# A change to a kernel

A Trainium2 kernel in raw Bass. Each change is traced through the code before it is run; then its result is given, and at the end why.

## The inputs

From the reference program:

~~~python
D_MODEL = 1024
BATCH = 1
SEQ = 256
DEPTH = 1
R_HEADS = 8
R_HEAD_DIM = 64
R_WIDTH = R_HEADS * R_HEAD_DIM
DECAY_LORA = 64
ICLR_LORA = 64
GATE_LORA = 160
LNX_EPS = 64e-5
R_COLS = 3 * R_WIDTH + DECAY_LORA + ICLR_LORA + GATE_LORA
N_Q_HEADS = 8
N_KV_HEADS = 2
GQA = N_Q_HEADS // N_KV_HEADS
HEAD_DIM = 64
N_WIDTH = N_Q_HEADS * HEAD_DIM
KV_WIDTH = N_KV_HEADS * HEAD_DIM
N_COLS = N_WIDTH + 6 * KV_WIDTH + 3 * N_Q_HEADS
CMP_BLOCK = 32
CMP_STRIDE = 16
CMP_HIDDEN = 256
SEL_BLOCK = 64
SEL_TOPK = 16
WINDOW = 512
Q_BLOCK = 128
ROPE_THETA = 500000.0
ROT_DIM = HEAD_DIM // 4
IN_COLS = R_COLS + N_COLS
MIX_WIDTH = R_WIDTH + N_WIDTH
D_FF = ((8 * D_MODEL + 3 * 256 - 1) // (3 * 256)) * 256
NORM_EPS = 1e-6
MASK = -1e30
FORCE = 1e6
DEPTH_2 = 2
CTX_LEN = 256
GRID_W = 64
N_MOD = 9
D_FF_2 = 2816
EPS = 1e-6
NEG_INF = -1e30
NA_HEADS = 4
NA_WIN_H_MAX = 8
NA_WIN_W = 16
NA_QCB = 16
NA_KCB = 32
NA_WIDTH = NA_HEADS * HEAD_DIM
POOL_WINDOWS = (2, 4, 8, 16)
POOL_GROUPS = 4
def setup_inputs(seed=0):
    out = dict(first_inputs(seed))
    for name, value in second_inputs(seed + 1).items():
        if name != "x":
            out[name + "_2"] = value
    return out
def setup_inputs(seed=0):
    import zlib
    import numpy as np
    out = dict(_drawn_inputs(seed))
    spreads = {}
    factors = {'norm_mix': 3.406,
     'w2': 3.703,
     'a0': 3.51,
     'k_k': 3.157,
     'lnx_w': 6.706,
     'lnx_b': 8.0,
     'pe_k': 8.0,
     'bk1': 8.0,
     'pe_v': 2.952,
     'bv1': 8.0,
     'norm_ffn': 3.924,
     'na_rpb_2': 8.0,
     'q_norm_g_2': 8.0,
     'k_norm_g_2': 8.0}
    for name, (base, spread) in spreads.items():
        noise = np.random.default_rng([zlib.crc32(name.encode()), seed]).standard_normal(out[name].shape)
        drawn = base * np.exp(spread * noise) if base else spread * noise
        out[name] = __import__('jax').numpy.asarray(drawn.astype(out[name].dtype))
    for name, factor in factors.items():
        out[name] = (out[name] * factor).astype(out[name].dtype)
    return out
~~~

## The kernel

This version passes the check below. Parts that the changes do not touch are left out, as marked.

~~~python
from contextlib import ExitStack
import math
import numpy as np
import concourse.bass as bass
from concourse import mybir
F32 = mybir.dt.float32
F32R = mybir.dt.float32r
I32 = mybir.dt.int32
ALU = mybir.AluOpType
ACT = mybir.ActivationFunctionType
AX_X = mybir.AxisListType.X
P = 128
D = 1024
KT = D // P
S = 256
T2 = 2 * S
FF = 2816
FT = FF // P
FH = FT // 2
R_COLS, N_COLS = 1824, 1304
LAYERS = 2
N_MOD = 9
HD = 64
# ... lines 24 to 29 left out
CH = KT * 2 * P
# ... lines 31 to 39 left out
    at, n = {}, 0
    for name, w in names:
        at[name] = (n, w)
        n += w
    return at, n
def const_array():
    at, n = const_layout()
# ... lines 47 to 103 left out
    for g, w in enumerate((2, 4, 8, 16)):
        lo = np.clip(t - w // 2, 0, S)
        hi = np.clip(t - w // 2 + w, 0, S)
# ... lines 107 to 115 left out
def vec_layout():
    names = [("norm_mix", 8), ("norm_ffn", 8), ("norm_final", 8), ("final_g", 8), ("norm_g", 48),
             ("mu", 15), ("w0", 4), ("a0", 4), ("k_k", 4), ("k_a", 4), ("r_k", 4), ("lnx_w", 4), ("lnx_b", 4),
             ("pe_k", 16), ("pe_v", 16), ("bk1", 2), ("bv1", 2), ("b_ada", 144), ("pool_scale", 4),
             ("q_g", 2), ("k_g", 2), ("c", 16)]
    at, n = {}, 0
    for name, w in names:
        at[name] = (n, w)
# ... lines 124 to 126 left out
VAT, VN = vec_layout()
# ... lines 128 to 131 left out
def one(ap):
    return ap.unsqueeze(1)
def wait(eng, sem, v):
    if not isinstance(v, int) or v > 0:
        eng.wait_ge(sem, v)
def chunk_loop(eng, base, n, body, lead=0, unroll=False):
# ... lines 138 to 141 left out
    if rest > 1:
        with eng.Fori(0, rest) as r:
# ... lines 144 to 149 left out
ADA = N_MOD * KT // 2
BATCHES = [(4, 5, 3), (9, 8, 3), (17, 3, 7)]
# ... lines 152 to 158 stand in the diff
    for first, n, _ in BATCHES:
        a, end = first, first + n
# ... lines 161 to 169 left out
class Product:
    def __init__(self, base, raw0, name, n, kt, mt, tokens, kind, first=0, tile0=0, ada=0, ada_at=(), inner=(0, 0)):
        self.base, self.name, self.n, self.kt, self.mt = base, name, n, kt, mt
        self.tokens, self.kind, self.first = tokens, kind, first
        self.ahead = None
        self.norm = None
# ... lines 176 to 181 stand in the diff
        self.raw0 = raw0
    def ada(self, k):
        return self.ada0 + self.ada_at.index(k)
    def place(self, k):
        return self.raw0 + k + sum(a <= k for a in self.ada_at) + (self.inner[1] if k >= self.inner[0] else 0)
    def loaded(self, k, r=0, back=0):
        x = self.place(k) - back
        return x // RING + r, x % RING
def plan():
    out = []
    n_ada = [0]
    def add(name, n, kt, mt, tokens, kind, first=0, tile0=0, ada_at=(), ):
        base = out[-1].end if out else 0
        raw0 = out[-1].raw0 + out[-1].n + len(out[-1].ada_at) + out[-1].inner[1] if out else 0
        if name == "w_out":
            raw0 += EARLY - AHEAD
            n_ada[0] = EARLY
        out.append(Product(base, raw0, name, n, kt, mt, tokens, kind, first, tile0, n_ada[0], tuple(ada_at),
                           INNER.get(name, (0, 0)) if first == 0 else (0, 0)))
        n_ada[0] += len(ada_at) + out[-1].inner[1]
    def add_gu(name, tokens, half, ada_at=()):
        head = RING if ada_at and half == 0 else 0
        if head:
            add(name, head, KT, 2, tokens, "gu")
        add(name, FH - head, KT, 2, tokens, "gu", half * FH + head, head, ada_at)
    add("w_in", 12, KT, 2, S, "proj1", ada_at=AHEAD_AT)
    add("w_tail", 1, KT, 1, S, "tail1")
    add("w_out", 4, KT, 2, S, "res")
    for half in range(2):
        add_gu("w_gu", S, half)
# ... lines 212 to 224 stand in the diff
        if a.kind != "tail1":
            a.ahead = b
# ... lines 227 to 231 left out
    for p, n in zip(gus, ["ffn", "0.0", "0.2", "1.0", "1.2"]):
        p.norm = n
    for p, n in zip(projs, ["0.1", "1.1"]):
        p.norm = n
    for p, n in zip(downs, ["0.0", "0.1", "1.0", "1.1", "final2"]):
        p.squares = n
# ... lines 238 to 243 stand in the diff
        if pr.name == "w_out":
            out += [(pr.base, a) for a in range(AHEAD, EARLY)]
        for k in range(pr.n):
            if k in pr.ada_at:
                out.append((pr.base + k, pr.ada(k)))
# ... lines 249 to 252 left out
def program(nc, dram, out):
    ctx = ExitStack()
    cursor = [16512]
    def place(name, shape, dt, off=None):
        n = int(np.prod(shape[1:])) * 4
        if off is None:
            off = cursor[0]
            cursor[0] += (n + 31) // 32 * 32
        return nc.alloc_sbuf_tensor_at(name, shape, dt, offset=off)
    def sem(name):
        return ctx.enter_context(nc.semaphore(name))
# ... lines 264 to 268 left out
    ff_hi = place("ff_hi", [P, FH, T2], F32R)
    ff_lo = place("ff_lo", [P, FH, T2], F32R)
    raw = [place(f"raw{i}", [P, CH], F32) for i in range(RING)]
# ... lines 272 to 275 left out
    vecs = place("vecs_sb", [P, VN], F32)
    at_mats = cursor[0]
    mats = place("mats_sb", [P, MN], F32)
    mod = place("mod", [P, LAYERS, N_MOD * KT, 2], F32)
    mod_tiles = mod[:].rearrange("p l j w -> p (l j) w")
    gmod = place("gmod", [P, LAYERS, 3, KT, 2], F32)
    half_gate = place("half_gate", [P, LAYERS, 2, KT, 2], F32)
    silu_c = place("silu_c", [P, KT, 32], F32)
# ... lines 284 to 305 left out
    psum = ctx.enter_context(nc.psum_tensor("ps", [P, 8, 512], F32))
    ps = [psum[:, i, :] for i in range(8)]
    def con(name, lo=0, hi=None):
        o, w = CAT[name]
        return consts[:, o + lo:o + (w if hi is None else hi)]
    def vcol(name, i=0, n=1, rows=slice(0, P)):
        o = VAT[name][0] + i
        return vecs[rows, o:o + n]
# ... lines 314 to 317 left out
    landed = [sem(f"landed{i}") for i in range(RING)]
    hi_ready = sem("hi_ready")
    lo_ready = sem("lo_ready")
# ... lines 321 to 347 left out
    dve_step = sem("dve_step")
    direct_landed = [sem(f"direct_landed{i}") for i in range(2)]
    direct_mult = sem("direct_mult")
# ... lines 351 to 356 stand in the diff
    lead_ready = sem("lead_ready")
    lead_used = sem("lead_used")
    shift_ready = sem("shift_ready")
    lift_mult = sem("lift_mult")
# ... lines 361 to 365 left out
    products = plan()
# ... lines 367 to 369 left out
    for pr in products:
# ... lines 371 to 382 left out
    norms = {"mix": (0, S), "ffn": (1, S)}
    for l in range(LAYERS):
# ... lines 385 to 388 left out
    def split_hi(act, c, at, slot, size):
        turn, b = at
        act.wait_ge(landed[b], 16 * (turn + 1))
        wait(act, chunk_mult, c - RING + 1)
        nc.scalar.activation(w_hi[slot][:, 0:size], raw[b][:, 0:size], ACT.Copy).then_inc(hi_ready, 1)
    def split_lo(dve, c, at, slot, size, cols=None, done=None):
        turn, b = at
        dve.wait_ge(hi_ready, c + 1)
        cols = slice(0, size) if cols is None else cols
        nc.vector.tensor_tensor(w_lo[slot][:, cols], raw[b][:, cols], w_hi[slot][:, cols].bitcast(F32),
                                ALU.subtract).then_inc(lo_ready if done is None else done, 1)
    def multiply(pe, pr, c, slot, banks, lhs, rhs, start=True, stop=True, before=None):
        pe.wait_ge(lo_ready, c + 1)
        wait(pe, chunk_drained, c - RING + 1)
# ... lines 403 to 422 left out
    def multiply_ada_part(pe, at, b, part, size):
        turn, slot = at
        pe.wait_ge(landed[slot], 16 * (turn + 1))
        n = KT // size
        for i in range(n):
            k = n * part + i
            w = raw[slot][:].rearrange("p (c k m f) -> p c k m f", c=size, m=2, f=P)[:, :, i]
            for g in range(4):
                c = slice(32 * g, 32 * (g + 1))
                last = nc.tensor.matmul(b[c].rearrange("p (c m f) -> p c m f", c=size, m=2), silu_c[:, k, :], w[:, :, :, c],
                                        start=k == 0, stop=k == KT - 1, tile_position=(0, 32 * g),
                                        skip_group_check=True)
        last.then_inc(ada_mult, 1)
    def multiply_ada(pe, at, b):
        turn, slot = at
        pe.wait_ge(landed[slot], 16 * (turn + 1))
        for k in range(KT):
            w = raw[slot][:, k * 2 * P:(k + 1) * 2 * P].rearrange("p (m f) -> p m f", m=2)
            for g in range(4):
                c = slice(32 * g, 32 * (g + 1))
                last = nc.tensor.matmul(b[c].rearrange("p (m f) -> p m f", m=2), silu_c[:, k, :], w[:, :, c],
                                        start=k == 0, stop=k == KT - 1, tile_position=(0, 32 * g))
        last.then_inc(ada_mult, 1)
    def multiply_shift(pe, pr):
        turn, slot = pr.loaded(0)
        pe.wait_ge(shift_ready, lifted(pr.norm) + 1)
        pe.wait_ge(landed[slot], 16 * (turn + 1))
        for k in range(KT):
            w = raw[slot][:].rearrange("p (m k f) -> p m k f", m=2, f=P)[:, :, k, :] if pr.kind == "gu" \
                else raw[slot][:, k * 2 * P:(k + 1) * 2 * P].rearrange("p (m f) -> p m f", m=2)
            for g in range(4):
                c = slice(32 * g, 32 * (g + 1))
                last = nc.tensor.matmul(ps[7][c, P:P + 64].rearrange("p (m f) -> p m f", m=2), shift_c[:, k, :],
                                        w[:, :, c], start=k == 0, stop=k == KT - 1, tile_position=(0, 32 * g))
# ... lines 457 to 463 stand in the diff
        dve.wait_ge(ada_turned, turned[0])
        to = 2 * a
        nc.vector.tensor_tensor(mod_tiles[:, bass.ds(to, 2 * n), :],
                                turn.rearrange("p (j f) -> p j f", f=32)[:, :, 0:2],
                                vecs[:, bass.ds(VAT["b_ada"][0] + to, 2 * n)].unsqueeze(2)
                                .to_broadcast([P, 2 * n, 2]), ALU.add).then_inc(ada_drained, n)
    early = [AHEAD]
    early_at = next(pr.raw0 for pr in products if pr.name == "w_out") - EARLY
# ... lines 472 to 483 left out
    def drain_shift(dve, key, step):
        dve.wait_ge(lift_mult, lifted(key) + 1)
# ... lines 486 to 491 left out
    def early_drain(dve, q):
        a, n, bk = BATCHES[q]
# ... lines 494 to 499 stand in the diff
    def inner_drain(dve, l, o):
        pr = inners[l]
        drain_ada(dve, pr.ada0 + 2 * o, 2, ps[6 + o % 2][:, S:S + P])
    inners = {"first" if p.name == "w_out" else int(p.name[-1]): p for p in products
# ... lines 504 to 509 left out
    def tokens_of(pr, i):
        if pr.kind == "proj2" and pr.name != "w_in_0" and IN2[i] not in (1, 2, 6):
# ... lines 512 to 515 left out
    def pe_lead(pe, pr, hooks):
# ... lines 517 to 520 left out
        pe.wait_ge(lo_ready, c + 1)
        wait(pe, chunk_drained, c - RING + 1)
        for k in range(KT):
            for hook in hooks.get(k, ()):
# ... lines 525 to 536 left out
    def pe_second_chunk(pe, pr, lhs):
        c = pr.base + 1
        n = tokens_of(pr, 1)
        pe.wait_ge(lo_ready, c + 1)
        wait(pe, chunk_drained, c - RING + 1)
# ... lines 542 to 554 left out
    def pe_third_by_halves(pe, pr, lhs):
        c = pr.base + 2
        pe.wait_ge(lo_ready, c + 1)
        wait(pe, chunk_drained, c - RING + 1)
# ... lines 559 to 569 left out
    def pe_product(pe, pr):
# ... lines 571 to 580 left out
        first = 0
# ... lines 582 to 588 left out
        elif pr.norm is not None:
# ... lines 590 to 592 left out
            else:
                pe.wait_ge(lo_ready, pr.base + 2)
            wait(pe, chunk_drained, pr.base)
            serial = units_before(pr.norm)
            nh = len(halves(pr.norm))
            for i, ks in [(i, [k]) for k in range(HEAD_K) for i in (0, 1)] + [(2, range(HEAD_K))] \
                    + [(i, range(HEAD_K, KT)) for i in range(RING)]:
                if i == 2 and ks[0] == 0:
                    pe.wait_ge(lo_ready, pr.base + RING)
# ... lines 602 to 633 left out
                pe_mixed(pe, attend_key(pr), k)
        def body(c, slot, k, r, before=None):
            if pr.kind == "proj1":
# ... lines 637 to 643 stand in the diff
            multiply(pe, pr, c, slot, [bank(slot, m, t) for m in range(pr.mt)], lhs, rhs, before=before)
        if pr.kind in ("down", "res"):
            body(pr.base, pr.base % RING, 0, 0, last_tile if pr.kind == "down" else mixed_tile)
            first = 1
        chunk_loop(pe, pr.base + first, pr.n - first, body, unroll=bool(pr.ada_at) or pr.kind == "proj1")
    def second_steps(pr, split, evac, hook, early=lambda: None):
        for i in range(pr.n):
            nxt = RING if i == 0 else i + 1
            if nxt < pr.n and (i == 0 or nxt > RING):
                split(pr.base + nxt, pr.loaded(nxt), (pr.base + nxt) % RING, pr.size)
            q = i - (pr.n - 2)
            if q >= 0:
                split(pr.end + q, pr.ahead.loaded(q), (pr.end + q) % RING, pr.ahead.size)
            if i == pr.n - 1:
                early()
            evac(pr.base + i, (pr.base + i) % RING, i)
            hook(i)
# ... lines 661 to 667 stand in the diff
            behind, at = (pr, pr.loaded(RING)) if pr.n > RING else (pr.ahead, pr.ahead.loaded(0))
            split(pr.base + RING, at, pr.base % RING, behind.size)
            for i in range(head):
                c = pr.base + i
                evac(c, c % RING, i)
            if pr.n == RING:
                return
        elif not chained:
            split(pr.base, pr.loaded(0), pr.base % RING, pr.size)
        soon = pr.squares is not None and pr.tokens == S and pr.ahead is not None
        if soon and hi:
            if pr.name == "w_out":
                split(pr.base + 1, pr.loaded(1), (pr.base + 1) % RING, pr.size)
            for i in range(pr.n):
                split(*two_behind(pr, i))
# ... lines 683 to 698 stand in the diff
                split(c + 1, pr.ahead.loaded(0), (c + 1) % RING, pr.ahead.size)
# ... lines 700 to 705 stand in the diff
            lead=0 if pr.norm is None else RING, unroll=context_ahead(pr, 0))
        for i in (pr.n - 2, pr.n - 1):
            body(pr.base + i, (pr.base + i) % RING, i, two_behind(pr, i))
    def staged_two_ahead(eng, pr, split, evac, hi=False):
        def body(c, slot, k, r):
            split(c + 2, pr.loaded(k + 2, r), (slot + 2) % RING, pr.size)
            evac(c, slot, k + RING * r)
        chunk_loop(eng, pr.base, pr.n - 2, body, unroll=leads(pr.squares) or context_ahead(pr, 0))
        ahead = [] if pr.ahead is None else [0, 1]
        if pr.squares == "0.0" and not hi:
            ahead.remove(1)
        for i in (pr.n - 2, pr.n - 1):
            c = pr.base + i
            while ahead and (hi or i == pr.n - 2 + ahead[0]):
                q = ahead.pop(0)
                split(pr.end + q, pr.ahead.loaded(q), (pr.end + q) % RING, pr.ahead.size)
            evac(c, c % RING, i)
# ... lines 723 to 727 left out
    chained = {pr.base: (n > 0 and products[n - 1].ahead is pr) or pr.name == "w_out" for n, pr in enumerate(products)}
    def attend_key(pr):
        return "first" if pr.name == "w_out" else int(pr.name[-1])
    def act_product(act, pr):
        t = pr.tokens
        def split(c, at, slot, size):
            split_hi(act, c, at, slot, size)
        def evac(c, slot, i):
            if pr.squares is not None:
                for m in range(pr.mt):
                    if m < pr.mt - 1 and isinstance(i, int) and i == pr.n - 1:
                        act.wait_ge(res_drained, ress.index(pr) + 1)
# ... lines 740 to 743 left out
                    wait(act, sq_added, added_before(pr.squares) + q - RING + 1)
# ... lines 745 to 764 left out
            if pr.kind == "proj2" and i == 0:
                n = tokens_of(pr, 0)
                for m in range(2):
                    act.wait_ge(scaled_ready, 2 * scaled_keys.index(pr.norm) + m + 1)
# ... lines 769 to 787 left out
            elif leads(pr.norm) and isinstance(i, int) and i == 0:
                act.wait_ge(scaled_ready, 2 * scaled_keys.index(pr.norm) + 1)
# ... lines 790 to 817 left out
    def add_square(dve, key, q, b, t):
        dve.wait_ge(sq_ready, KT * norm_serial(key) + q + 1)
        wait(dve, sq_added, added_before(key) + q)
        nc.vector.tensor_tensor(silu_g[:, 0:t], silu_g[:, 0:t], b[:, 0:t], ALU.add).then_inc(sq_added, 1)
    def dve_product(dve, pr, step, gate=None):
        t = pr.tokens
        def split(c, at, slot, size):
# ... lines 825 to 844 left out
        def evac(c, slot, i):
            first_lead = leads(pr.norm) and isinstance(i, int) and i == 0
            if pr.kind == "gu":
# ... lines 848 to 851 left out
                if first_lead:
                    up = gu[(slot + 2) % RING]
                    dve.wait_ge(scaled_ready, 2 * scaled_keys.index(pr.norm) + 2)
# ... lines 855 to 867 left out
            if pr.kind == "proj2" and i == 0:
# ... lines 869 to 871 left out
                dve.wait_ge(scaled_ready, 2 * scaled_keys.index(pr.norm) + 2)
# ... lines 873 to 879 left out
            for m in range(pr.mt):
# ... lines 881 to 910 left out
                if m < pr.mt - 1 and pr.squares is not None and isinstance(i, int) and i == pr.n - 1:
                    last.then_inc(res_drained, 1)
            last.then_inc(chunk_drained, 1)
            if pr.inner[1] and pr.kind == "res" and i == 1:
# ... lines 915 to 917 left out
                if key != "first":
                    dve_mods(dve, step, key, (2,))
# ... lines 920 to 922 left out
            if pr.squares is not None and not (isinstance(i, int) and i == pr.n - 1):
# ... lines 924 to 935 left out
        if pr.kind == "proj2":
            second_steps(pr, split, evac, lambda i: dve_second(dve, int(pr.name[-1]), i, step),
                         lambda: dve_early(dve, int(pr.name[-1]), step))
            return
        if pr.squares is not None:
# ... lines 941 to 944 left out
        if whole(pr):
            staged_whole(dve, pr, evac_whole)
# ... lines 947 to 953 stand in the diff
    def sq_cols(pr):
        return T2 if pr.squares == "0.0" else pr.tokens
    def summed_last(key):
        return 1 if key == "mix" else 0 if leads(key) else squared[key].mt
    def added_before(key):
        return sum(KT - summed_last(k) for k in list(norms)[:norm_serial(key)])
    def spreads_before(key):
        return sum(norms[k][1] // S + (k == "ffn") - (k == "0.0") for k in list(norms)[:norm_serial(key)])
    def columns(key):
        return {"ffn": 4, "0.0": 2}.get(key, norms[key][1] // P)
# ... lines 964 to 967 left out
    def norm_serial(key, a=False):
        keys = a_norms if a else list(norms)
        return keys.index(key)
    def units_before(key):
        return sum(KT * len(halves(k)) for k in a_norms[:a_norms.index(key)] if not whole_key(k))
    def gain(key, k, w):
        if "." not in key:
            name, i = {"mix": ("norm_mix", k), "ffn": ("norm_ffn", k), "final2": ("final_g", k)}[key]
# ... lines 976 to 987 left out
    feeds = {pr.norm: pr for pr in products if pr.norm is not None}
# ... lines 989 to 1004 left out
        if pr.squares in ("0.2", "1.2") and i < 2:
# ... lines 1006 to 1015 left out
        first, second = lead_tiles(key)
# ... lines 1017 to 1041 left out
    def copy_shift(dve, key):
        wait(dve, lift_mult, lifted(key))
# ... lines 1044 to 1076 left out
        pr = feeds.get(key)
# ... lines 1078 to 1081 left out
    def act_norm(act, key):
        n = norm_serial(key)
        left = splits_left(key)
        if key == "mix":
            for k in range(KT):
                wait(act, sq_added, k - RING + 1)
# ... lines 1088 to 1095 left out
        for c, at, slot, size in left[1:-1] if key == "mix" else left:
# ... lines 1097 to 1102 left out
        for k, parts in unit_order(key):
            if leads(key) and key not in after_res:
                if k < KT - 1:
                    act.wait_ge(lead_used, (KT - 1) * lead_keys.index(key) + k + 1)
# ... lines 1107 to 1118 left out
    def pe_norm(pe, key):
        n, t = norm_serial(key), norms[key][1]
        mean = con("ones")[:, 0:1]
        if key in alone:
            pr = alone[key]
            pe.wait_ge(ada_drained, pr.ada0)
# ... lines 1125 to 1168 left out
    def dve_norm(dve, key, step):
# ... lines 1170 to 1245 left out
        if leads(key):
            if key in alone:
                dve.wait_ge(ada_drained, alone[key].ada0 + 1)
# ... lines 1249 to 1272 left out
    def dve_mods(dve, step, l, ns):
        dve.wait_ge(ada_drained, ADA * l + 12 * (ns[-1] + 1))
        for n in ns:
            g = vcol("norm_g", (3 * l + n) * KT, KT).unsqueeze(2).to_broadcast([P, KT, 2])
            j = (3 * n + 1) * KT
            last = nc.vector.scalar_tensor_tensor(gmod[:, l, n], mod[:, l, j:j + KT, :], 1.0, g, ALU.add, ALU.mult)
            if l == 0 and n == 0:
                step(last)
                nc.vector.tensor_tensor(first_gain[:], gmod[:, 0, 0, :, 0], vcol("norm_final", 0, KT), ALU.mult)
        for i, j in enumerate((2, 8)):
            if 3 * ns[0] > j or j > 3 * ns[-1] + 2:
                continue
            last = nc.vector.tensor_scalar(half_gate[:, l, i], mod[:, l, j * KT:(j + 1) * KT, :], 0.5, None,
                                           ALU.mult)
        step(last)
# ... lines 1288 to 1299 left out
    hc = place("hc", [P, 4, 2 * NCMP], F32)
    kc = place("kc", [P, 2 * NCMP], F32)
    vct = place("vct", [P, 2, HD], F32)
# ... lines 1303 to 1308 stand in the diff
    lift = place("lift", [P, 2, 2], F32)
    lifts = [place(f"lifts{i}", [P, 2], F32) for i in range(RING)]
    def slot4(name, i, shape=(P, 4, S)):
# ... lines 1312 to 1513 left out
    def pe_ahead(pe, k):
        if k == 3:
            pe.wait_ge(silu_c_ready, 1)
        elif k == 4:
            pe.wait_ge(ada_drained, 1)
# ... lines 1519 to 1534 left out
        elif k == 11:
            pe.wait_ge(rw_dve, RD["kinv"])
            pe.wait_ge(ada_drained, AHEAD)
# ... lines 1538 to 1591 left out
    def dve_rwkv(dve, step):
# ... lines 1593 to 1633 left out
        def upper(i):
            V.tensor_tensor(a16[i][:], bank_pair(4 * i)[:, :, 0, :], bc(con("m16"), 8), ALU.mult).then_inc(rw_dve, 1)
        def outside(i):
            V.tensor_tensor(aoff[i][:], bank_pair(4 * i)[:, :, 0, :], bc(con("moff"), 8), ALU.mult)
            V.tensor_tensor(rb[i][:], bank_pair(4 * i)[:, :, 1, :], bc(con("m_u"), 8), ALU.mult).then_inc(rw_dve, 1)
# ... lines 1639 to 1644 left out
        for i in range(2):
# ... lines 1646 to 1648 left out
            V.tensor_tensor(rk[i][:], x2[:, :, 1, :], bc(con("m_u"), 8), ALU.mult).then_inc(rw_dve, 1)
        for i in range(2):
            dve.wait_ge(rw_dve, RD[f"a16.{i}"])
            V.tensor_tensor(tinv[i][:], a16[i][:], bc(con("ident64"), 8), ALU.add).then_inc(rw_dve, 1)
# ... lines 1653 to 1668 left out
        for i in range(2):
            for c in range(2):
                s = 2 * i + c
                rows = slice(c * HD, (c + 1) * HD)
                dve.wait_ge(rw_pe, RP[f"u.{s}"])
                dve.wait_ge(rw_dve, RD[f"qv.{i}"])
                V.tensor_tensor(ut[i][rows].rearrange("p (b m) t -> p b (m t)", b=2), psum[rows, UB:UB + 2, 0:256],
                                qq[i][rows].rearrange("p (b m) t -> p b (m t)", b=2), ALU.add).then_inc(rw_dve, 1)
# ... lines 1677 to 1784 left out
    def pe_rwkv(pe):
# ... lines 1786 to 1822 left out
        pe.wait_ge(ada_drained, BATCHES[1][0])
        half = [slice(0, HD), slice(HD, P)]
# ... lines 1825 to 1909 left out
        def outputs(i):
            for c in range(2):
                for m in range(4):
                    for par in range(2):
                        j = 4 * par + m
                        o = ps[4 + 2 * i + c][half[par], m * CHUNK:(m + 1) * CHUNK]
                        M(o, v_tok[half[c], i, tok_cols(j)], rk[i][half[c], j, :], start=m == 0, stop=False,
                          skip_group_check=True)
                        last = M(o, ut[i][half[c], j, :], rb[i][half[c], j, :], start=False, stop=False,
                                 skip_group_check=True)
# ... lines 1920 to 2010 left out
                j.col, j.tile, j.tok = i * P, 4 + m, mixed_at("first")
# ... lines 2012 to 2052 left out
        slot = (score_slot(key) + j % 2) % RING
# ... lines 2054 to 2058 left out
    def pe_scores(pe, key, t):
        _, jobs, j0 = stage_of[key]
        j, x = j0 + t, jobs[t]
        wait(pe, at_exp, j - 1)
# ... lines 2063 to 2076 left out
    def pe_attend(pe, key):
# ... lines 2078 to 2081 left out
        def turn(j, x):
            for par in range(2):
                pe.wait_ge(at_norm, 2 * j + par + 1)
                wait(pe, at_pt, 2 * (j - 1) + par + 1)
# ... lines 2086 to 2089 left out
        def pv(j, x):
            shared = j - j0 < inners[key].inner[1]
            pe.wait_ge(at_pt, 2 * j + 2)
            if j % 2 == 0:
                wait(pe, at_olo, j // 2 - 1)
# ... lines 2095 to 2100 left out
            if x.cmp is not None:
                for par in range(2):
                    last = nc.tensor.matmul(o[HALF[par]], x.cmp[par][0], x.cmp[par][1], start=False, stop=True,
                                            skip_group_check=shared)
            last.then_inc(at_pv, 1)
        n = len(jobs)
        for t in range(n + 3):
# ... lines 2108 to 2111 left out
            if 3 <= t < inners[key].inner[1] + 3:
# ... lines 2113 to 2115 left out
                if key == "first" and t == 5:
                    pe.wait_ge(ada_drained, EARLY)
                if t % 2:
                    wait(pe, at_olo, (j0 + t - 3) // 2 - 1)
# ... lines 2120 to 2124 left out
    def act_attend(act, key):
        _, jobs, j0 = stage_of[key]
        n = len(jobs)
        def exps(t, par):
# ... lines 2129 to 2131 left out
            wait(act, at_trans, 2 * (j - 2) + par + 1)
# ... lines 2133 to 2140 left out
        def turned(t, par):
            j, x = j0 + t, jobs[t]
            act.wait_ge(at_trans, 2 * j + par + 1)
            if par == 0:
                wait(act, at_pv, j - 1)
# ... lines 2146 to 2168 left out
    def dve_max(dve, key, t, step):
# ... lines 2170 to 2174 left out
        if x.scaled:
            wait(dve, at_exp, j - 1)
# ... lines 2177 to 2213 left out
        first = EARLY_JOBS
# ... lines 2215 to 2259 left out
    def pe_first(pe):
        nc.tensor.matmul(ps[1][:, S:S + 2 * NCMP], con("rot1"), kc[:], start=True, stop=True).then_inc(pr_pe, 1)
# ... lines 2262 to 2275 left out
        for hh in range(8):
            par, g = hh % 2, hh // 4
            rows = slice(par * HD, (par + 1) * HD)
# ... lines 2279 to 2290 left out
        pe.wait_ge(ada_drained, BATCHES[2][0])
# ... lines 2292 to 2305 left out
    def act_first(act):
        nc.scalar.activation(unit_r[:], con("ident"), ACT.Copy).then_inc(ahead_ready, 1)
        nc.scalar.activation(ahead_r[:], con("causal"), ACT.Copy, scale=1 / SCALE).then_inc(ahead_ready, 1)
# ... lines 2309 to 2325 left out
    def dve_first(dve, step):
# ... lines 2327 to 2351 left out
        V.tensor_tensor(cs[:], cs[:], cmx[:].unsqueeze(2).to_broadcast([P, 16, NCMP]), ALU.subtract).then_inc(pr_dve, 1)
# ... lines 2353 to 2368 left out
        V.tensor_tensor(cs[:], cs[:], cfac[:].unsqueeze(2).to_broadcast([P, 16, NCMP]), ALU.mult).then_inc(pr_dve, 1)
# ... lines 2370 to 2400 left out
    def pe_second(pe, pr, i, m):
# ... lines 2402 to 2405 left out
        def turn(tile, b):
# ... lines 2407 to 2416 left out
        elif (i, m) == (4, 0):
# ... lines 2418 to 2426 left out
            M(ps[6][:, 0:S], con("rot2"), p2[:, 12, 0:S], start=False, stop=True,
              skip_group_check=True).then_inc(pr_pe, 1)
# ... lines 2429 to 2474 left out
        for at, v, b in ((4, 2, 7), (5, 0, 7), (6, 1, 6)):
# ... lines 2476 to 2539 left out
    def load_bias(eng, l):
        for q in range(4):
            for i in range(2):
                for r in range(2):
# ... lines 2544 to 2546 left out
                    eng.dma_start(dst, src).then_inc(nb_loaded, 16)
# ... lines 2548 to 2563 left out
    def pool_mix(pool, l):
        G = nc.gpsimd
        def pstep(ins):
            pool_count[0] += 1
            ins.then_inc(pool_step, 1)
            pool.wait_ge(pool_step, pool_count[0])
        for w in range(2 if l == 0 else 1):
# ... lines 2571 to 2575 left out
            inv = con("pool_inv").rearrange("p (a b) -> p a b", a=2)
            for n, (d0, d1) in enumerate(((1, 0), (1, 1), (2, 2), (4, 4))):
                lo, hi = 8, S + 24
                a, b = pu[n % 2], pu[1 - n % 2]
                pstep(G.tensor_tensor(b[:, :, lo:hi], a[:, :, lo - d0:hi - d0], a[:, :, lo + d1:hi + d1], ALU.add))
                rows = slice((n % 2) * HD, (n % 2 + 1) * HD)
                pstep(G.tensor_tensor(dst[n // 2][rows], b[rows, n // 2, 16:16 + S], inv[rows, n // 2, :], ALU.mult))
# ... lines 2583 to 2586 left out
    flow = []
    todo = list(products)
    def take(n):
        return [("product", todo.pop(0)) for _ in range(n)]
    def take_ffn():
        n = 1
        while n < len(todo) and todo[n].norm is None and todo[n].kind in ("gu", "down"):
            n += 1
# ... lines 2595 to 2608 stand in the diff
    def _(sp):
        sp.dma_start(h[:, :, 0:S], dram["x"][:, :, 0:S]).then_inc(x_loaded, 16)
        sp.dma_start(vecs[:], dram["vecs"]).then_inc(consts_loaded, 16)
        sp.dma_start(consts[:, 0:2 * P], dram["consts"][:, 0:2 * P]).then_inc(consts_loaded, 16)
        def load_ada(sp, b, a, part, size):
            if size == 1:
                sp.dma_start(raw[b][:], dram["w_ada"][a]).then_inc(landed[b], 16)
                return
            n = KT // size * 2 * P
            src = dram["w_ada"][a - part:a - part + size].rearrange("c p x -> p c x")
# ... lines 2619 to 2625 stand in the diff
                x = pr.place(k) - back - RING
                if x >= 0:
                    for s, v in freed_by[x]:
                        sp.wait_ge(s, v + RING * r)
            def load(c, slot, k, r, pr=pr):
                i = k + RING * r
                if k == pr.inner[0]:
                    for a in range(pr.inner[1]):
                        free(k, r, pr.inner[1] - a)
                        b = pr.loaded(k, r, pr.inner[1] - a)[1]
                        load_ada(sp, b, pr.ada0 + a, a % 2, min(pr.inner[1], 2))
                if k in pr.ada_at:
                    free(k, r, 1)
                    b = pr.loaded(k, r, 1)[1]
                    sp.dma_start(raw[b][:], dram["w_ada"][pr.ada(k)]).then_inc(landed[b], 16)
                free(k, r, 0)
                b = pr.loaded(k, r)[1]
                sp.dma_start(raw[b][:, 0:pr.size], source(pr, i)).then_inc(landed[b], 16)
                if isinstance(c, int) and c == RING - 1:
                    sp.dma_start(pos_i[:], dram["positions"].to_broadcast([P, S])).then_inc(pos_loaded, 16)
# ... lines 2646 to 2653 left out
            if pr.name == "w_out":
                for a in range(AHEAD, EARLY):
# ... lines 2656 to 2658 left out
                    for s, v in freed_by[x - RING]:
# ... lines 2660 to 2662 left out
            chunk_loop(sp, pr.base, pr.n, load, 2 * RING if pr.inner[1] or leads(pr.norm) else RING, bool(pr.ada_at) or pr.kind in ("proj1", "proj2"))
# ... lines 2664 to 2693 left out
    def _(act):
# ... lines 2695 to 2699 left out
        for kind, x in flow:
# ... lines 2701 to 2716 left out
    def _(dve):
        made = [0]
        def step(ins):
            made[0] += 1
            ins.then_inc(dve_step, 1)
            dve.wait_ge(dve_step, made[0])
        for i, v in enumerate((1e-6, 64e-5, 1e-6 * 2.0 ** -20)):
            last = nc.vector.memset(eps[:, i:i + 1], v)
        step(last)
        nc.vector.memset(silu_c[:], 0.0).then_inc(silu_c_cleared, 1)
        dve.wait_ge(consts_loaded, 32)
        dve.wait_ge(x_loaded, 16)
        for kind, x in flow:
            if kind == "norm":
                if x == "0.0":
# ... lines 2732 to 2738 left out
            elif kind == "product":
# ... lines 2740 to 2746 left out
                elif x.name in ("w_out_0", "w_out_1"):
                    l = int(x.name[-1])
                    gate = lambda j, w, l=l: mod[:, l, bass.ds(5 * KT + j, 1), w:w + 1].rearrange("p a b -> p (a b)")
                dve_product(dve, x, step, gate)
# ... lines 2751 to 2758 stand in the diff
            elif kind == "attend":
                dve_attend(dve, x, step)
def kernel(**inputs):
# ... lines 2762 to 2770 left out
    def ffn(gate, up):
        return _np.concatenate([chunks(gate, P), chunks(up, P)], axis=2)
    def down(w):
        return _np.concatenate([chunks(w[:FH * P], P), chunks(w[FH * P:], P)], axis=0)
    w_in = g["w_in"][0]
    tail = _np.zeros((D, P), w_in.dtype)
# ... lines 2777 to 2779 left out
    def put(name, a, o=0, rows=P):
        vec[:rows, VAT[name][0] + o:VAT[name][0] + o + a.shape[1]] = a
# ... lines 2782 to 2790 left out
    put("b_ada", cols(g["b_ada_2"]))
# ... lines 2792 to 2843 left out
~~~

## The check

Each version is built for the chip and then run in the instruction-level simulator with its race detector on. The run must end, and the outputs must be finite and agree with the reference within bounds. A version can fail by a data race, a semaphore race, a deadlock, NaN or inf, wrong values, a read of memory that it has not written, or a refusal by the build. The simulator fills memory that was never written with NaN and refuses most reads of bytes that still belong to an earlier tile.

## Change 1, to the kernel above

~~~diff
--- before.py
+++ after.py
@@ -152,7 +152,7 @@
 EARLY = 20
 AHEAD_AT = (3, 8, 9, 10)
 AHEAD = len(AHEAD_AT)
-INNER = {"w_out": (1, 8), "w_out_0": (2, 24), "w_out_1": (2, 10), "w_gu": (2, 1), "w_gu1_0": (2, 1), "w_in_0": (2, 1),
+INNER = {"w_out": (1, 8), "w_out_0": (2, 16), "w_out_1": (2, 4), "w_gu": (2, 1), "w_gu1_0": (2, 1), "w_in_0": (2, 1),
          "w_gu2_0": (2, 1), "w_gu1_1": (2, 1), "w_in_1": (2, 1)}
 def groups():
     out = {}
@@ -176,6 +176,7 @@
         self.squares = None
         self.tile0 = tile0
         self.ada0, self.ada_at = ada, ada_at
+        self.summed = bool(ada_at) and name in ("w_gu2_0", "w_gu1_1")
         self.inner = inner
         self.size = kt * mt * P
         self.end = base + n
@@ -212,13 +213,13 @@
         add("w_dn", KT, FH, 1, S, "down", half * KT)
     for l in range(LAYERS):
         for half in range(2):
-            add_gu(f"w_gu1_{l}", T2, half, range(4) if l == 0 and half == 0 else ())
+            add_gu(f"w_gu1_{l}", T2, half, range(4) if l == 0 and half == 0 else range(2, FH) if l and half else ())
             add(f"w_dn1_{l}", KT, FH, 1, T2, "down", half * KT)
         add(f"w_in_{l}", 7, KT, 2, T2, "proj2")
         t = T2 if l == 0 else S
         add(f"w_out_{l}", 4, KT, 2, t, "res")
         for half in range(2):
-            add_gu(f"w_gu2_{l}", t, half)
+            add_gu(f"w_gu2_{l}", t, half, range(2, FH, 2) if l == 0 and half else ())
             add(f"w_dn2_{l}", KT, FH, 1, t, "down", half * KT)
     assert n_ada[0] == LAYERS * ADA
     for a, b in zip(out, out[1:]):
@@ -238,6 +239,14 @@
     for p, n in zip(ress, ["ffn", "0.2", "1.2"]):
         p.squares = n
     return out
+SUMMED = [pr.ada(k) for pr in plan() if pr.summed for k in pr.ada_at]
+ONE_ROW = ADA + 5 * KT // 2
+def rows_of(a):
+    return 1 if a >= ONE_ROW else 2
+def rows_before(a):
+    return KT * sum(rows_of(b) for b in SUMMED if b < a)
+def multiplied(a):
+    return a - sum(b < a for b in SUMMED)
 def load_order(products):
     out = []
     for pr in products:
@@ -351,6 +360,8 @@
     silu_c_ready = sem("silu_c_ready")
     silu_c_cleared = sem("silu_c_cleared")
     ada_mult = sem("ada_mult")
+    row_step = sem("row_step")
+    row_folded = sem("row_folded")
     ada_drained = sem("ada_drained")
     ada_turned = sem("ada_turned")
     lead_hi_ready = sem("lead_hi_ready")
@@ -457,7 +468,7 @@
         last.then_inc(lift_mult, 1)
     turned = [0]
     def drain_ada(dve, a, n, b, turn=None):
-        dve.wait_ge(ada_mult, a + n)
+        dve.wait_ge(ada_mult, multiplied(a + n))
         turned[0] += 1
         turn = rt[:, 0:64 * n] if turn is None else turn
         nc.vector.transpose(turn, b).then_inc(ada_turned, 1)
@@ -494,6 +505,45 @@
         drain_ada(dve, a, n, ps[bk][:, 0:64 * n])
     def stream_drain(dve, a):
         drain_ada(dve, a, 1, ps[6][:, 0:64], flat(mx[:])[:, 0:64])
+    def rows_due(pr, k):
+        return [j for j in pr.ada_at if j - 2 + rows_of(pr.ada(j)) == k]
+    def dve_rows(dve, pr, k):
+        a, (turn, slot) = pr.ada(k), pr.loaded(k, 0, 1)
+        dve.wait_ge(landed[slot], 16 * (turn + 1))
+        wait(dve, row_folded, SUMMED.index(a))
+        n = rows_before(a)
+        w_t = raw[slot][:].rearrange("p (k f) -> p k f", f=2 * P)
+        for i in range(KT):
+            for w in range(rows_of(a)):
+                c = silu_c[:, i, w:w + 1]
+                if i == 0:
+                    ins = nc.vector.tensor_scalar(row_sum[:, w, :], w_t[:, i, :], c, None, ALU.mult)
+                else:
+                    dve.wait_ge(row_step, n + 1 - rows_of(a))
+                    ins = nc.vector.scalar_tensor_tensor(row_sum[:, w, :], w_t[:, i, :], c, row_sum[:, w, :], ALU.mult,
+                                                         ALU.add)
+                ins.then_inc(row_step, 1)
+                n += 1
+    def fold_rows(pe, pr, k):
+        for j in rows_due(pr, k):
+            a = pr.ada(j)
+            pe.wait_ge(row_step, rows_before(a + 1))
+            pe.wait_ge(ada_drained, a)
+            for m in range(2):
+                for w in range(rows_of(a)):
+                    last = nc.tensor.matmul(ps[6][:, 2 * m + w:2 * m + w + 1], row_sum[:, w, m * P:(m + 1) * P],
+                                            con("ones")[:, 0:1], start=m == 0 and w == 0, stop=True,
+                                            skip_group_check=True)
+            last.then_inc(row_folded, 1)
+    def dve_rows_end(dve, pr, k):
+        for j in rows_due(pr, k):
+            a = pr.ada(j)
+            dve.wait_ge(row_folded, SUMMED.index(a) + 1)
+            n = rows_of(a)
+            nc.vector.scalar_tensor_tensor(mod_tiles[:, 2 * a:2 * a + 2, 0:n],
+                                           ps[6][:, 0:4].rearrange("p (m w) -> p m w", m=2)[:, :, 0:n], float(D),
+                                           vecs[:, VAT["b_ada"][0] + 2 * a:VAT["b_ada"][0] + 2 * a + 2].unsqueeze(2)
+                                           .to_broadcast([P, 2, n]), ALU.mult, ALU.add).then_inc(ada_drained, 1)
     def inner_ada(pe, l, a):
         pr = inners[l]
         multiply_ada_part(pe, pr.loaded(pr.inner[0], 0, pr.inner[1] - a), ps[6 + a // 2 % 2][:, S:S + P], a % 2, 2)
@@ -637,7 +687,9 @@
                 pe_ahead(pe, first + k)
             if first + k == pr.n - 1 and isinstance(c, int) and leads(pr.squares) and "." in pr.squares:
                 multiply_shift(pe, feeds[pr.squares])
-            if first + k in pr.ada_at:
+            if pr.summed:
+                fold_rows(pe, pr, first + k)
+            elif first + k in pr.ada_at:
                 pe.wait_ge(ada_drained, pr.ada(first + k))
                 wait(pe, chunk_drained, c - RING + 1)
                 multiply_ada(pe, pr.loaded(first + k, 0, 1), ps[6][:, 0:64])
@@ -661,7 +713,7 @@
     def two_behind(pr, i):
         at, q = (pr, i + 2) if i + 2 < pr.n else (pr.ahead, i + 2 - pr.n)
         return pr.base + i + 2, at.loaded(q), (pr.base + i + 2) % RING, at.size
-    def staged(eng, pr, split, evac, chained, evac_ada=None, hi=False):
+    def staged(eng, pr, split, evac, chained, evac_ada=None, hi=False, rows=None, rows_end=None):
         head = 0
         if pr.norm is not None:
             head = RING
@@ -683,16 +735,20 @@
                 evac(pr.base + i, (pr.base + i) % RING, i)
             return
         def body(c, slot, k, r):
-            if head + k in pr.ada_at and evac_ada is not None:
+            if head + k in pr.ada_at and evac_ada is not None and not pr.summed:
                 evac_ada(pr.ada(head + k))
             if k or pr.name not in ("w_out_0", "w_out_1"):
                 split(c + 1, pr.loaded(head + k + 1, r), (slot + 1) % RING, pr.size)
             if soon and k == pr.n - 2:
                 split(c + 2, pr.ahead.loaded(0), (slot + 2) % RING, pr.ahead.size)
+            if pr.summed and rows is not None and head + k + 2 in pr.ada_at:
+                rows(pr, head + k + 2)
             evac(c, slot, head + k + RING * r)
+            if pr.summed and rows is not None:
+                rows_end(pr, head + k)
         chunk_loop(eng, pr.base + head, pr.n - 1 - head, body, unroll=bool(pr.ada_at) or leads(pr.squares) or context_ahead(pr, 0) or pr.kind == "proj1")
         c = pr.end - 1
-        if pr.n - 1 in pr.ada_at and evac_ada is not None:
+        if pr.n - 1 in pr.ada_at and evac_ada is not None and not pr.summed:
             evac_ada(pr.ada(pr.n - 1))
         if pr.ahead is not None:
             if not soon:
@@ -700,6 +756,8 @@
             if pr.ahead.norm and not soon:
                 split(c + 2, pr.ahead.loaded(1), (c + 2) % RING, pr.ahead.size)
         evac(c, c % RING, pr.n - 1)
+        if pr.summed and rows is not None:
+            rows_end(pr, pr.n - 1)
     def staged_whole(eng, pr, body):
         chunk_loop(eng, pr.base, pr.n - 2, lambda c, slot, k, r: body(
             c, slot, k + RING * r, (c + 2, pr.loaded(k + 2, r), (slot + 2) % RING, pr.size)),
@@ -947,7 +1005,8 @@
         elif two_ahead(pr):
             staged_two_ahead(dve, pr, split, evac)
         else:
-            staged(dve, pr, split, evac, chained[pr.base], lambda a: stream_drain(dve, a))
+            staged(dve, pr, split, evac, chained[pr.base], lambda a: stream_drain(dve, a),
+                   rows=lambda x, k: dve_rows(dve, x, k), rows_end=lambda x, k: dve_rows_end(dve, x, k))
     squared = {pr.squares: pr for pr in products if pr.squares is not None}
     ress = [pr for pr in products if pr.kind == "res"]
     projs = [pr for pr in products if pr.kind == "proj2"]
@@ -1303,6 +1362,7 @@
     at_rope = cursor[0]
     cos1 = place("cos1", [P, S], F32)
     sin1 = place("sin1", [P, S], F32)
+    row_sum = place("row_sum", [P, 2, 2 * P], F32, at_rope)
     at_pos = cursor[0]
     pos_i = place("pos_i", [P, S], I32)
     shift_c = place("shift_c", [P, KT, 32], F32, at_pos)
@@ -2595,14 +2655,15 @@
         return take(n)
     flow += [("norm", "mix")] + take(2) + [("rwkv", None), ("first", None), ("attend", "first")]
     def with_mods(steps, l):
-        at = 2 if l == 0 else 1
+        at = 2 if l[0] == 0 else 1
         return steps[:-at] + [("mods", l)] + steps[-at:]
-    flow += take(1) + [("norm", "ffn")] + with_mods(take_ffn(), 0)
+    flow += take(1) + [("norm", "ffn")] + with_mods(take_ffn(), (0, (0, 1)))
     for l in range(LAYERS):
-        flow += [("norm", f"{l}.0")] + take_ffn() + [("norm", f"{l}.1")] + take(1)
+        flow += [("norm", f"{l}.0")] + (with_mods(take_ffn(), (l, (1,))) if l else take_ffn())
+        flow += [("norm", f"{l}.1")] + take(1)
         flow += [("attend", l)]
         flow += take(1) + [("norm", f"{l}.2")]
-        flow += with_mods(take_ffn(), l + 1) if l + 1 < LAYERS else take_ffn()
+        flow += with_mods(take_ffn(), (l + 1, (0,))) if l + 1 < LAYERS else take_ffn()
     flow += [("norm", "final2")]
     block = ctx.enter_context(nc.Block())
     @block.sync
@@ -2619,7 +2680,7 @@
             sp.dma_start(raw[b][:].rearrange("p (c x) -> p c x", c=size),
                          src[:, :, n * part:n * (part + 1)]).then_inc(landed[b], 16)
         lifts = {pr.base: lifted(key) + 1 for key, pr in feeds.items() if "." in key}
-        freed_by = [[(ada_mult, ada + 1)] if ada >= 0 else [(lo_ready, c + 1)] + [(lift_mult, lifts.get(c))] * (c in lifts)
+        freed_by = [[(row_step, rows_before(ada + 1))] if ada in SUMMED else [(ada_mult, multiplied(ada + 1))] if ada >= 0 else [(lo_ready, c + 1)] + [(lift_mult, lifts.get(c))] * (c in lifts)
                     for c, ada in load_order(products)]
         for pr in products:
             def free(k, r, back, pr=pr):
@@ -2751,8 +2812,8 @@
             elif kind == "rwkv":
                 dve_rwkv(dve, step)
             elif kind == "mods":
-                dve_mods(dve, step, x, (0, 1))
-                if x == 0:
+                dve_mods(dve, step, *x)
+                if x[0] == 0:
                     copy_shift(dve, "0.0")
             elif kind == "first":
                 dve_first(dve, step)
~~~

### Trace

1. Hunks in order.
   - `INNER` drops `w_out_0` from 24 to 16 and `w_out_1` from 10 to 4.
   - `Product` gains `summed`.
   - `plan` gives `ada_at` to the second halves of `w_gu2_0` and `w_gu1_1`.
   - New `SUMMED`, `ONE_ROW`, `rows_of`, `rows_before`, `multiplied`.
   - New semaphores `row_step` and `row_folded`; `drain_ada` now waits on `multiplied(a + n)`.
   - New `dve_rows`, `fold_rows` (bank 6, columns 0:4) and `dve_rows_end` (writes `mod_tiles`).
   - The PE body and `staged` call them.
   - `row_sum` is placed at `at_rope`.
   - `with_mods` takes tuples, splitting layer 1's mods into (0,) and (1,).
   - `freed_by` uses `row_step` for summed tiles.

2. Does the ada count still close? `ADA` = 36, so the total must be 72, and `FH` = 11. `w_out` starts at 20 and adds 8 (28). `w_gu` gives 29, `w_gu1_0` 30 then 34, `w_in_0` 35, `w_out_0` 51, `w_gu2_0` first half 52. Its second half uses `range(2, 11, 2)`, five tiles, giving 57. `w_gu1_1` first half gives 58 and its second half `range(2, 11)` adds nine, giving 67. `w_in_1` gives 68 and `w_out_1` 72. The assertion holds.

3. Which tiles are summed, and with how many rows? `SUMMED` = 52..56 and 58..66. `ONE_ROW` = 36 + 20 = 56. Tiles 52..55 have two rows; 56 and 58..66 have one. `rows_before(56)` is 64, `rows_before(57)` is 72, and the last total is 144.

4. Is the `row_step` chain ordered? For two rows, at count n, the previous write of the same row is n-2, and the wait is n+1-2 = n-1, which covers it. For one row the wait is n, which covers n-1. The first write of a tile waits `row_folded` for the earlier fold, and that fold waited for all earlier sums. One engine increments each semaphore. This closes.

5. Can PE and DVE block each other? In `w_gu2_0`, DVE chunk 0 sums tile 52 (j=2). PE folds it before multiplying chunk 2, and DVE adds it to `mod` after evacuating chunk 2. DVE at chunk 2 sums tile 53 after `row_folded >= 1`; PE needs only chunks 0 and 1 evacuated and `ada_drained >= 52` from the first half. At the end, tile 56 (j=10) is summed at chunk 8 after fold 55 at PE chunk 8, folded at chunk 9 and drained at chunk 9. In `w_gu1_1`, j=2 is summed at 0 and folded at 1; j=10 is summed at 8 and folded at 9. No cycle appears.

6. Do raw loads reach in time? RING is taken as 3, from six gu banks. In `w_gu1_1` the order is c0, c1, A2, c2, A3, c3, A4. A3 reuses c1, whose split is in DVE chunk 0. c3 reuses A2, summed in chunk 0. A4 reuses c2, split in chunk 1. Each predecessor comes earlier on DVE than its consumer. `freed_by` waits for `rows_before(ada + 1)`, meaning the whole tile. Both consumers wait the landing semaphore.

7. Is the fold's arithmetic right? `w_t` is `p (k f)`, matching `multiply_ada`'s k slices. `row_sum[:, w, 128 columns]` as stationary and one ones-column give [128,1]. The `float(D)` factor pairs with a mean vector, named `mean = con("ones")[:, 0:1]`. Only the first matmul has `start`, clearing the bank's written bits. The Trainium skill (PSUM) states that a matmul without the first flag overwrites where the bit is clear, so the other columns are right. All operands are F32, and DVE reads one PSUM tensor.

8. Can bank 6 collide? `fold_rows` waits `ada_drained >= a`, so DVE's preceding read is complete, and DVE waits `row_folded`. The gu products use the other banks for six outputs. Whether an omitted norm line touches bank 6 here is not shown.

9. Is `row_sum` clear of live data? It covers 2048 bytes, exactly `cos1` plus `sin1` at 1024 each. Their writers belong to the first model. Any other users of `at_rope` would stand in omitted lines, so this remains unresolved without evidence of a fault.

10. Are the mods called late enough? (1,(0,)) waits 48, reached at `w_out_0` (51). (1,(1,)) waits 60 and runs before the last `w_dn1_1`, after `w_gu1_1` has reached 67. It reads chunk 4, j 32..39, tiles 52..55, all two-row. `w_out_1`'s (2,) waits 72. No count is unreachable.

11. Who writes the second column of `mod` for one-row tiles? Originally `drain_ada` writes `turn...[:, :, 0:2]`, both columns. Now `dve_rows_end` writes `mod_tiles[:, 2 * a:2 * a + 2, 0:n]` with n = 1. So for tiles 58..66, layer 1 j = 44..61, column 1 loses its only printed writer; tile 56 likewise loses j = 40, 41.

12. Is that column read? `dve_mods(dve, step, 1, (2,))` runs from `w_out_1`. With n = 2, j = 7 * 8 = 56, and `mod[:, l, j:j + KT, :]` takes j 56..63 with both columns. These are tiles 64..67. Tiles 64, 65 and 66 are one-row; 67 comes from `w_in_1` with both. Hence j 56..61, column 1, is read with no printed write. `half_gate` for j 64..71 reads tiles 68..71, drained by `inner_drain` with both columns, so that part is sound.

13. Could an earlier write cover those bytes? `mod` has its own cursor slot, with no offset. The printed clears are `eps` and `silu_c`; the diff adds none for `mod`. In the old code `ada_drained` reaching 72 meant every element written, so a clear had no purpose. A clear in an omitted line is possible but nothing printed shows one. Column 1 of `gmod` is probably not consumed for S tokens, so final values could be finite, but the instruction itself takes in unwritten bytes on every schedule.

14. Weighing: the sum, fold and ring protocols close. The deciding place is `gmod[:, 1, 2]`, which reads the column that `0:n` leaves unwritten. This is forecast to surface as a never-written read, with NaN as its visible form; a pass needs an unseen clear of `mod` or tolerance of an unused NaN.

Verdict before the run: it reads memory that it has not written, or goes out of bounds (chance of passing: 30 in 100).

### Result

The version read memory that it had not written, or went out of bounds.

~~~text
RuntimeError: Attempt to read data for sbuf tensor mod_66 (id: 23) accessed memory that's partially uninitialized
~~~

## Trying a fix

Steps 11 and 12 found this. The message's `mod` is the tile whose layer 1 column 1 stays unwritten for one-row tiles 56 and 58 to 66; `mod_66` and id 23 are labels, and no instruction is named. A start-up clear covers every reader.

~~~diff
--- before.py
+++ after.py
@@ -2782,4 +2782,5 @@
             ins.then_inc(dve_step, 1)
             dve.wait_ge(dve_step, made[0])
+        nc.vector.memset(mod_tiles[:, 2 * ONE_ROW:2 * LAYERS * ADA, 1:2], 0.0)
         for i, v in enumerate((1e-6, 64e-5, 1e-6 * 2.0 ** -20)):
             last = nc.vector.memset(eps[:, i:i + 1], v)
~~~

The memset fills column 1 of `mod_tiles` entries 112 to 143 before any drain, and the following `step(last)` orders it ahead of later vector writes and reads. Tiles drained with both columns overwrite the zeros. Layer 1's last stages use S tokens, so column 1 should be unused and finite. No space or semaphore count changes. The remaining risk is a fault hidden behind this one, such as a `row_sum` overlap or a bank 6 clash in omitted lines. Chance of passing: 77 in 100.

The patched version passed the check.

The run confirms that the start-up clear of column 1 ends the refusal and that outputs agree; no chip ran it. It only quiets the check: apart from zeros in place of unwritten bytes, the program appears to compute the same outputs. No part of the change is given up. Narrowing the `(2,)` read in `dve_mods` to column 0 might serve too, if no omitted line reads the other column.

## Why change 1 failed

The deciding rule is that no vector instruction may read unwritten bytes, even where its result is unused; it comes from the check. Before the change, `drain_ada` wrote both columns (`[:, :, 0:2]`), which protected the two-column reads. The zeros are no modulation. If no omitted line uses that column for layer 1's S tokens, a chip would put stale values only into unused columns, so only the checker would object.

The trace in hindsight. Steps 11 and 12 decided it: the `0:n` write against the two-column read of j = 56..63. The tile, j, ada and row counts recount correctly.

Step 5 is false in "PE needs only chunks 0 and 1 evacuated". The fold before chunk 2 waits `row_step` >= 16 and `ada_drained` >= 52. With RING = 3, chunk 1's own wait is `chunk_drained` >= base - 1, so no chunk of this product need be evacuated. Its finding of no cycle stands. Step 14's "NaN as its visible form" did not hold either: the simulator refused the read itself.

RING = 3 in steps 5 and 6, the content of "ones" in step 7, other users of bank 6 in step 8 and of `at_rope` in step 9 rest on omitted lines or guesses. The patched version's pass does not fix the value of RING, but it shows that none of these is a fault in the simulator. Step 13's doubt about an unseen clear is settled by the message.

To carry over. When a change narrows a write to fewer columns because the rest are unused, check every later instruction that still reads the full width, since this check refuses unwritten bytes even where the result is never used.
